# A change to a kernel

A Trainium2 kernel in raw Bass for eight cores. Each change is traced through the code before it is run; then its result is given, and at the end why.

## The inputs

From the reference program:

~~~python
D_MODEL = 1024
BATCH = 16
SEQ = 2048
DEPTH = 1
ATTN_Q_HEADS = 8
ATTN_KV_HEADS = 2
ATTN_HEAD_DIM = 64
WINDOW = 128
REL_BUCKETS = 32
REL_MAX_DIST = 128
DN_HEADS = 4
DN_HEAD_DIM = 128
DN_CONV = 4
DN_CHUNK = 64
D_FF = 2816
FFN_CONV = 3
RMS_EPS = 1e-6
L2_EPS = 1e-6
N_MOD = 6
NEG_INF = -1e30
ATTN_Q_DIM = ATTN_Q_HEADS * ATTN_HEAD_DIM
ATTN_KV_DIM = ATTN_KV_HEADS * ATTN_HEAD_DIM
DN_DIM = DN_HEADS * DN_HEAD_DIM
IN_SPLIT_SIZES = (ATTN_Q_DIM, ATTN_KV_DIM, ATTN_KV_DIM, 3 * DN_DIM, DN_DIM, DN_HEADS, DN_HEADS, D_MODEL, D_MODEL)
IN_DIM = sum(IN_SPLIT_SIZES)
def setup_inputs(seed: int = 0) -> dict:
    key = jax.random.key(seed)
    ks = jax.random.split(key, 22)
    f32 = jnp.float32
    L = DEPTH
    def normal(k, shape, scale):
        return jax.random.normal(k, shape, f32) * scale
    def gain(k, shape):
        return 1.0 + 0.05 * jax.random.normal(k, shape, f32)
    dt = jnp.exp(jax.random.uniform(ks[11], (L, DN_HEADS), f32, math.log(1e-3), math.log(1e-1)))
    return {
        'x': normal(ks[0], (BATCH, SEQ, D_MODEL), 1.0),
        'c': normal(ks[1], (BATCH, D_MODEL), 1.0),
        'ada_w': normal(ks[2], (L, D_MODEL, N_MOD * D_MODEL), 0.5 * D_MODEL ** -0.5),
        'ada_b': normal(ks[3], (L, N_MOD * D_MODEL), 0.02),
        'norm_mix_pre': gain(ks[4], (L, D_MODEL)),
        'norm_mix_post': gain(ks[5], (L, D_MODEL)),
        'norm_ffn_pre': gain(ks[6], (L, D_MODEL)),
        'norm_ffn_post': gain(ks[7], (L, D_MODEL)),
        'w_in': normal(ks[8], (L, D_MODEL, IN_DIM), D_MODEL ** -0.5),
        'dn_conv_w': normal(ks[9], (L, DN_CONV, 3 * DN_DIM), DN_CONV ** -0.5),
        'dn_a_log': jnp.log(jax.random.uniform(ks[10], (L, DN_HEADS), f32, 1.0, 16.0)),
        'dn_dt_bias': dt + jnp.log(-jnp.expm1(-dt)),
        'dn_norm_w': gain(ks[12], (L, DN_HEAD_DIM)),
        'attn_sinks': normal(ks[13], (L, ATTN_Q_HEADS), 1.0),
        'rel_bias': normal(ks[14], (REL_BUCKETS, ATTN_Q_HEADS), 0.5),
        'w_attn_branch': normal(ks[15], (L, ATTN_Q_DIM, D_MODEL), ATTN_Q_DIM ** -0.5),
        'w_dn_branch': normal(ks[16], (L, DN_DIM, D_MODEL), DN_DIM ** -0.5),
        'w_out': normal(ks[17], (L, D_MODEL, D_MODEL), D_MODEL ** -0.5),
        'ffn_w_up': normal(ks[18], (L, D_MODEL, 2 * D_FF), D_MODEL ** -0.5),
        'ffn_conv_w': normal(ks[19], (L, FFN_CONV, 2 * D_FF), FFN_CONV ** -0.5),
        'ffn_w_down': normal(ks[20], (L, D_FF, D_MODEL), D_FF ** -0.5),
    }
~~~

## The kernel

This version passes the check below. Parts that the changes do not touch are left out, as marked.

~~~python
import contextlib
import numpy as np
import concourse.bass as bass
import concourse.mybir as mybir
from concourse.bass_utils import run_bass_kernel_spmd
F32 = mybir.dt.float32
BF16 = mybir.dt.bfloat16
AF = mybir.ActivationFunctionType
ALU = mybir.AluOpType
AX = mybir.AxisListType
D = 1024
KC = 8
SEQ = 2048
NSEQ = 2
T = 512
NB = T // 128
NT = SEQ // T
NTILES = NSEQ * NT
# ... lines 19 to 24 left out
V_ADAB, V_NMP, V_NMPOST, V_NFP, V_NFPOST, V_DNC, V_FFC, V_DNW, NV = 0, 48, 56, 64, 72, 80, 128, 260, 261
C_ID, C_U, C_M2, C_J, NCONST = 0, 128, 256, 384, 512
NX = 384
NSLOT = 4
AHEAD = NSLOT - 1
def _t5_bucket(dist):
    dist = np.maximum(dist, 0)
    max_exact = 16
    scaled = np.log(np.maximum(dist, 1).astype(np.float32) / np.float32(max_exact)) / np.float32(np.log(128 / 16))
    large = max_exact + (scaled.astype(np.float32) * np.float32(16)).astype(np.int32)
    large = np.minimum(large, 31)
    return np.where(dist < max_exact, dist, large)
def _host_consts():
    c = np.zeros((128, NCONST), np.float32)
    i = np.arange(128)
    c[:, C_ID:C_ID + 128] = np.eye(128, dtype=np.float32)
    c[:, C_U:C_U + 128] = (i[:, None] <= i[None, :]).astype(np.float32)
    c[:, C_M2:C_M2 + 128] = np.where(i[None, :] < i[:, None], -BIG, 0.0)
    c[:, C_J:C_J + 128] = (i[:, None] + i[None, :] == 127).astype(np.float32)
    sel = np.zeros((33, NX), np.float32)
    for xx in range(NX):
        d = 255 - xx
        if 0 <= d < 128:
            sel[_t5_bucket(np.array(d)), xx] = 1.0
        else:
            sel[32, xx] = 1.0
    lm = np.zeros((128, 7 * 128), np.float32)
    for l in range(7):
        n = 1 << l
        m = ((i[:, None] // (2 * n)) == (i[None, :] // (2 * n))) & ((i[:, None] % (2 * n)) >= n) & ((i[None, :] % (2 * n)) < n)
        z = np.eye(128) - m
        lm[:, l * 128:(l + 1) * 128] = z.T if l == 0 else z
    return c, sel, lm
class Sig:
    def __init__(self, sem, marks):
        self.sem = sem
        self.marks = marks
        self.n = 0
    def up(self, mark):
        assert self.marks[self.n % len(self.marks)] == mark, (self.marks, self.n, mark)
        self.n += 1
        return self.sem, 1
    def at(self, mark, rnd=0):
        assert rnd >= 0
        return self.sem, rnd * len(self.marks) + self.marks.index(mark) + 1
class Sigs:
    def __init__(self, j, own, both):
        self.j = j
        self.own = {m: s for s in own for m in s.marks}
        self.both = {m: s for s in both for m in s.marks}
    def up(self, mark):
        return (self.own if mark in self.own else self.both)[mark].up(mark)
    def at(self, mark, n=0):
        return self.own[mark].at(mark, n) if mark in self.own else self.both[mark].at(mark, 2 * n + self.j)
class Met:
    def __init__(self, eng):
        self.eng = eng
        self.seen = {}
    def wait_ge(self, sem, value):
        if self.seen.get(sem.name, 0) < value:
            self.eng.wait_ge(sem, value)
            self.seen[sem.name] = value
def v3(u, a, b):
    return u[:, 0:a * b].rearrange("p (a b) -> p a b", a=a, b=b)
def r4(u):
    return u[:, 0:512].rearrange("p (h i) -> p h i", h=4)
def col4(c):
    return c.unsqueeze(2).to_broadcast([128, 4, 128])
DN_START = {0: 0, 1: 3, 2: 23, 3: 26}
DN_LAST = 22
def _mixin(base, extra, first=0):
    out = []
    for i, b in enumerate(base):
        out.append(b)
        if first <= i < first + len(extra):
            out += extra[i - first]
    for e in extra[max(0, len(base) - first):]:
        out += e
    return out
def _pn_chain(t, w):
# ... lines 105 to 134 stand in the diff
        s += [("up", t, pr, 0), ("up", t, pr, 1)]
    s.append(("hid", t))
    for oc in range(8):
        s += [("dw", t, oc, 0), ("dw", t, oc, 1)]
    return s
def _dn_rounds(t):
    out = []
    for rnd in range(max(DN_START.values()) + DN_LAST + 1):
        r = []
        for b in range(NB):
            p = rnd - DN_START[b]
            if 0 <= p <= DN_LAST:
                r.append(("dn", t, b, p))
        out.append(r)
    return out
def _sched():
    s = [("ada", 0), ("ada", 1), ("bias",), ("wc",)]
# ... lines 152 to 158 stand in the diff
        if rounds:
            k = 0
            for i, r in enumerate(rounds):
                s += r
                while k < len(ffn) * (i + 1) // len(rounds):
                    s.append(ffn[k])
                    k += 1
        else:
            s += ffn
        y2 = [[("y2", t - 1, b), ("p2", t - 1, b), ("out", t - 1, b)] + ([("xl", t + 1, b)] if t + 1 < NTILES else []) for b in range(NB)] if t else []
        if t == NTILES:
            s += [x for l in y2 for x in l]
# ... lines 171 to 192 stand in the diff
PE_AT = [0.25, 0.25, 0.25, 0.25, 0.5, 0.5, 0.55, 0.25]
PE_DN = {0: 0.6, 1: 0.9, 2: 0.5, 4: 0.25, 17: 0.25, 18: 0.25, 19: 0.75, 22: 0.25}
def _pe_us(st):
    if st[0] == "at":
        return PE_AT[st[3]]
    if st[0] == "dn":
        return PE_DN.get(st[3], 0.35 if 5 <= st[3] < 17 else 0.0)
    return PE_US.get(st[0], 0.0)
def _frags(eng, st):
    k = st[0]
    if k == "dn":
        two = {"ACT": lambda p: p == 1 or 5 < p < 16 and p % 4 == 0, "DVE": lambda p: p in (0, 2), "POOL": lambda p: p in (1, 2)}
        return [st + (i,) for i in range(2 if eng in two and two[eng](st[3]) else 1)]
    if eng == "ACT":
        if k == "up":
            return [st] + ([("ge",) + st[1:3]] if st[3] else [])
        if k == "at" and st[3] == 3:
            return [st, ("es",) + st[1:3]]
    if eng == "DVE":
        if k in ("pw", "p2"):
            return [("var", k) + st[1:], ("y", k) + st[1:]]
        if k == "at" and st[3] == 6:
            return [("den",) + st[1:3], st]
        if k == "g":
            return [st + (0,), st + (1,)]
    if eng == "POOL":
        if k in ("pw", "p2"):
            return [("pr", k) + st[1:], ("po", k) + st[1:]]
        if k == "up":
            return [("up",) + st[1:], ("hi",) + st[1:3]] if st[3] else []
    return [st]
def _lag(eng, f):
    t = LAGS.get(eng, {})
    if f[0] in ("at", "dn"):
        return t.get((f[0],) + f[3:], t.get(f[0], 0.0))
    if f[0] in ("var", "y", "pr", "po"):
        return t.get(f[:2], 0.0)
    if f[0] in ("up", "g") and len(f) > 2:
        return t.get((f[0], f[-1]), 0.0)
    return t.get(f[0], 0.0)
def _orders():
    o = {}
    for eng in ("PE", "ACT", "DVE", "POOL", "SP"):
        at, l = 0.0, []
        for i, st in enumerate(SCHED):
            for j, f in enumerate(_frags(eng, st)):
                l.append((at + _lag(eng, f), i, j, f))
# ... lines 240 to 246 stand in the diff
    if k == "q":
        return [(t, "q")]
    if k in ("k", "v"):
        return [(t, "kvg")]
    if k == "cvP":
        return [(t, ("dq", "dk", "dv")[st[2] // 4])]
    if k == "z":
        return [(t, "z")]
    if k in ("ma", "md"):
        return [(t, k + str(st[2] // 2))]
    if k == "wo":
        return [(t, "wo0"), (t, "wo1")]
    if k == "up":
        return [(t, f"up{st[2] // 2}")]
    if k == "dw":
        return [(t, f"dn{st[2] // 2}{st[3]}")]
    return []
UNITS = []
UNIT_NO = {}
for _st in ORDER["PE"]:
    for _u in _units_of(_st):
        if _u not in UNIT_NO:
            UNIT_NO[_u] = len(UNITS)
            UNITS.append(_u)
NAMES = []
for _t, _n in UNITS:
    if _n not in NAMES:
        NAMES.append(_n)
def _banks():
    pos = {"L": 0, "H": 0}
    bk = {}
    def one(ring):
        b = pos[ring] % 4 + (4 if ring == "H" else 0)
        pos[ring] += 1
        return b
    def pair(ring):
        pos[ring] += pos[ring] % 2
        b = pos[ring] % 4 + (4 if ring == "H" else 0)
        pos[ring] += 2
        return b
    for st in ORDER["PE"]:
        k = st[0]
        if k == "pnT":
            bk[st] = one("L" if st[2] else "H")
        elif k in ("q", "k", "v", "cvP", "cvN", "z", "up"):
            bk[st] = one("H")
        elif k == "dw":
            bk[st] = one("H") if st[3] == 0 else bk["dw", st[1], st[2], 0]
        elif k == "y2":
            bk[st] = pair("H")
        elif k in ("wo", "gw"):
            bk[st] = pair("L")
        elif k == "at":
            bk[st] = one("L")
        elif k in ("ma", "md"):
            bk[st] = (one("L"), one("L"))
    return bk
BANK = _banks()
DN_SEQ = ["gc", "k", "v", "gcb", "kk", "qk", "at"]
for _l in range(1, 6):
    DN_SEQ += [f"y{_l}", f"v{_l}", f"u{_l}"]
DN_SEQ += ["y6", "u6", "kS", "vn", "o", "su"]
DN_PAR = {n: i % 2 for i, n in enumerate(DN_SEQ)}
DN_PAR["yt"] = DN_PAR["su"]
PN_NO = {st: i for i, st in enumerate(s_ for s_ in SCHED if s_[0] == "pnA")}
PN_M = {}
for _st in SCHED:
    if _st[0] == "pnT" and (_st[1], _st[2]) not in PN_M:
        PN_M[_st[1], _st[2]] = len(PN_M)
PO_NO = {}
for _st in SCHED:
    if _st[0] in ("p2", "pw"):
        PO_NO[_st] = len(PO_NO)
SC_NO = {st: i for i, st in enumerate(s_ for s_ in SCHED if s_[0] == "at" and s_[3] < 4)}
SQ_NO = {st: i for i, st in enumerate(s_ for s_ in ORDER["ACT"] if s_[0] in ("pnA", "p2", "pw"))}
def build_program():
    nc = bass.Bass("TRN2", target_bir_lowering=False)
    def dram(name, shape, dt=F32, kind="ExternalInput"):
        return nc.dram_tensor(name, list(shape), dt, kind=kind).ap()
    x = dram("x", [NSEQ, SEQ, D])
    cT = dram("cT", [D, NSEQ])
    ada_w = dram("ada_w", [D, 6 * D])
    vecs = dram("vecs", [128, NV])
    rowc = dram("rowc", [1, 16])
    w_in = dram("w_in", [D, 4872])
    w_a = dram("w_a", [512, D])
    w_d = dram("w_d", [512, D])
    w_o = dram("w_o", [D, D])
    w_up = dram("w_up", [D, 2 * DFF])
    w_dn = dram("w_dn", [DFF, D])
    relb = dram("relb", [32, 8])
    consts = dram("consts", [128, NCONST])
    selc = dram("selc", [33, NX])
    lmask = dram("lmask", [128, 7 * 128])
    out = dram("out", [NSEQ, SEQ, D], kind="ExternalOutput")
    escr = dram("escr", [8, NX], kind="Internal")
    def wv(w, c0, n):
        return w[:, c0:c0 + n].rearrange("(kc p) n -> p kc n", p=128)
    unit_len = {n: 4096 for n in NAMES}
    unit_src = {}
    unit_src["q"] = [(lambda u, g=g, c=c: u[:, :].rearrange("p (kc c g h) -> p kc c g h", kc=8, c=4, g=2, h=64)[:, :, c, g, :],
                      wv(w_in, AQ + g * 256 + c * 64, 64)) for g in range(2) for c in range(4)]
    unit_src["kvg"] = [(lambda u: v3(u, 8, 264)[:, :, 0:256], wv(w_in, AK, 256)),
                       (lambda u: v3(u, 8, 264)[:, :, 256:264], wv(w_in, DBETA, 8))]
    unit_len["kvg"] = 8 * 264
    for nm, c0 in (("dq", DQ), ("dk", DK), ("dv", DV), ("z", DZ)):
        unit_src[nm] = [(lambda u: v3(u, 8, 512), wv(w_in, c0, 512))]
    for i in range(4):
        for nm, c0, w in (("ma", GA, w_a), ("md", GD, w_d)):
            unit_src[f"{nm}{i}"] = [(lambda u: v3(u, 12, 256)[:, 0:8, :], wv(w_in, c0 + 256 * i, 256)),
                                    (lambda u: v3(u, 12, 256)[:, 8:12, :], w[:, 256 * i:256 * (i + 1)].rearrange("(kc p) n -> p kc n", p=128))]
            unit_len[f"{nm}{i}"] = 12 * 256
    for hf in range(2):
        unit_src[f"wo{hf}"] = [(lambda u: v3(u, 8, 512), wv(w_o, hf * 512, 512))]
    for j in range(11):
        unit_src[f"up{j}"] = [(lambda u, two=two: u[:, :].rearrange("p (kc two n) -> p kc two n", kc=8, two=2, n=256)[:, :, two, :],
                               wv(w_up, two * DFF + 256 * j, 256)) for two in range(2)]
    for p in range(4):
        for hf in range(2):
            unit_src[f"dn{p}{hf}"] = [(lambda u: v3(u, 11, 256), w_dn[hf * 1408:(hf + 1) * 1408, p * 256:(p + 1) * 256].rearrange("(fc p) n -> p fc n", p=128))]
            unit_len[f"dn{p}{hf}"] = 11 * 256
    wsc = {n: dram("wsc_" + n, [128, unit_len[n]], BF16, kind="Internal") for n in NAMES}
    with contextlib.ExitStack() as st:
        def sb(name, n, dt=F32):
            return st.enter_context(nc.sbuf_tensor(name, [128, n], dt))
        cst = sb("cst", NCONST)
        ident = cst[:, C_ID:C_ID + 128]
        Umat = cst[:, C_U:C_U + 128]
        M2 = cst[:, C_M2:C_M2 + 128]
        Jm = cst[:, C_J:C_J + 128]
        identb = sb("identb", 128, BF16)[:, :]
        mk = v3(sb("mk", 7 * 128, BF16), 7, 128)
        ones1 = sb("ones1", 2, BF16)[:, 0:1]
        half16 = sb("half16", 48)
        phalf, mhalf, mone = half16[:, 0:16], half16[:, 16:32], half16[:, 32:48]
        vec = sb("vec", NV)
        rowb = sb("rowb", 16)
        nea = sb("nea", 4)[:, :]
        nsink = sb("nsink", 8)[:, :]
        cact = sb("cact", KC * NSEQ)
        cactb = v3(sb("cactb", KC * NSEQ, BF16), KC, NSEQ)
# ... lines 388 to 390 left out
        wc = [[sb(f"wc{w}{s}", KC) for s in range(NSEQ)] for w in range(2)]
# ... lines 392 to 401 left out
        uT = [v3(sb(f"uT{i}", KC * T, BF16), KC, T) for i in range(2)]
        wring = [sb(f"wr{i}", 4096, BF16) for i in range(NSLOT)]
        modv = [v3(sb(f"mod{v}", KC * NSEQ), KC, NSEQ) for v in range(6)]
# ... lines 405 to 428 left out
        m1 = v3(sb("m1", KC * T, BF16), KC, T)
# ... lines 430 to 438 left out
        for j in range(2):
            o = 14592 * j
            d = {n: r4(at_byte(rN, o + 1024 * i, 512, BF16)) for i, n in enumerate(names)}
# ... lines 442 to 444 left out
            for i, n in enumerate(["gc", "tail", "glb", "ss", "rs"]):
                d[n] = at_byte(rN, o + 14336 + 16 * i, 4, F32)
            dset.append(d)
# ... lines 448 to 456 left out
        y2T = v3(at_byte(rF, 0, 4096, F32), KC, T)
# ... lines 458 to 480 left out
        cast_of = {n: n[:2] + str(int(n[2]) // 2) if n[:2] in ("ma", "md") else n[:3] if n[:2] == "dn" else n for n in NAMES}
        cast_n = {c: 16 * sum(len(unit_src[n]) for n in NAMES if cast_of[n] == c) for c in set(cast_of.values())}
        d_cast = {c: sem("d_c_" + c) for c in sorted(cast_n)}
# ... lines 484 to 525 left out
        V_dn = [Sigs(j, [sig(f"v_dn{j}", "tail", "FE", "G", "V1", "z1", "u1", "z2", "z3", "u3", "z4", "z5", "u5", "z6", "R", "vn"),
                         sig(f"v_dy{j}", "ss", "t", "y1")], v_all) for j in range(2)]
# ... lines 528 to 535 left out
        def unit_done(u):
# ... lines 537 to 545 left out
            if n[:2] == "ma":
                return P_ma.at("b", t * 8 + 2 * int(n[2]) + 1)
            if n[:2] == "md":
                return P_md.at("g", t * 8 + 2 * int(n[2]) + 1)
            if n[:2] == "wo":
# ... lines 551 to 561 left out
        def first_of(t):
            return t % NT == 0
# ... lines 564 to 566 left out
        def resid_in(t, w_, b):
            if w_ == 0:
                return d_x[t % 2][b], 16 * (t // 2 + 1)
            return G_po.at("x", PO_NO["pw", t, b])
        block = st.enter_context(nc.Block())
        @block.tensor
        def _(pe):
# ... lines 574 to 585 left out
            def ada(v):
# ... lines 587 to 590 left out
                for part in range(2):
                    i4 = (2 * v + part) % 4
                    w.wait_ge(d_ada[i4], 16 * ((2 * v + part) // 4 + 1))
                    sl = v3(ada_s[i4], KC, 512)
                    pr = take(5 + part, V_ada.at(f"c{part}", v))
                    for kc in range(KC):
                        i = mm(out=pr[0:NSEQ, :], lhsT=cactb[:, kc, :], rhs=sl[:, kc, :], start=kc == 0, stop=kc == KC - 1)
# ... lines 598 to 613 left out
            def gw(which, s):
                n = 2 * s + which
                pg = take2(BANK["gw", which, s], A_gw.at("w", n))
                w.wait_ge(*V_gw.at("c", n))
                for k in range(KC):
                    i = mm(out=pg[:, k * 128:(k + 1) * 128], lhsT=gset[:, k:k + 1].to_broadcast([128, 128]), rhs=ident, start=True, stop=True)
                i.then_inc(*P_gw.up("w"))
            def pnT(t, w_, kc):
                m = PN_M[t, w_]
                n = m * 4 + kc // 2
                p = take(BANK["pnT", t, w_, kc], (V_u if kc % 2 else A_u).at("u", n))
                for b in range(NB):
                    w.wait_ge(*(V_xn if b % 2 else A_xn).at(f"x{b}", m))
                    i = pe.transpose(out=p[:, blk(b)], in_=xn[:, b, kc * 128:(kc + 1) * 128], identity=ident)
                i.then_inc(*P_pn.up("t"))
            def u_in(m, kc):
                w.wait_ge(*(V_u if kc % 2 else A_u).at("u", m * 4 + kc // 2))
            def proj(p, wu, c0, t, w_):
                m = PN_M[t, w_]
                for kc in range(KC):
                    u_in(m, kc)
                    i = mm(out=p, lhsT=wu[:, kc, c0:c0 + 128], rhs=uT[t % 2][:, kc, :], start=kc == 0, stop=kc == KC - 1)
# ... lines 636 to 644 left out
            def v_(t, i2):
                wk = v3(slot(t, "kvg"), 8, 264)
                p = take(BANK["v", t, i2], A_v.at("t", 2 * t + i2), V_v.at("d", 2 * t + i2))
                for b in (2 * i2, 2 * i2 + 1):
                    for kc in range(KC):
                        i = mm(out=p[:, (b % 2) * 136:(b % 2) * 136 + 136], lhsT=uT[t % 2][:, kc, blk(b)], rhs=wk[:, kc, 128:264], start=kc == 0, stop=kc == KC - 1)
                i.then_inc(*P_v.up("v"))
            def cvP(t, c):
                nm_ = ("dq", "dk", "dv")[c // 4]
                w.wait_ge(*unit_in(t, nm_))
                p = take(BANK["cvP", t, c], V_cv.at("ab"[c % 2] + "2", t * 6 + c // 2))
                proj(p, v3(slot(t, nm_), 8, 512), (c % 4) * 128, t, 0).then_inc(*P_cv.up("c"))
            def cvN(t, c):
                n8 = t * 8 + c
                p = take(BANK["cvN", t, c], V_ss.at("s", n8))
# ... lines 660 to 663 left out
            def z(t, b):
# ... lines 665 to 667 left out
                for kc in range(KC):
                    i = mm(out=p, lhsT=uT[t % 2][:, kc, blk(b)], rhs=wz[:, kc, :], start=kc == 0, stop=kc == KC - 1)
                i.then_inc(*P_z.up("z"))
            def at(t, b, i_):
# ... lines 672 to 699 left out
                elif i_ == 6:
# ... lines 701 to 704 left out
                    for h in range(8):
                        for ik, kb in enumerate(kbs):
# ... lines 707 to 715 left out
            def dn(t, b, ph, _part):
# ... lines 717 to 778 left out
                elif ph == 17:
                    p = bank("kS", VD.at("R", n))
                    w.wait_ge(*GN.at("qd", n))
                    if first_of(t) and b == 0:
                        w.wait_ge(*G_zd.at("sb", t // NT))
# ... lines 784 to 813 left out
            def ma(t, c):
                n = t * 8 + c
                bg, bb = BANK["ma", t, c]
                w.wait_ge(*unit_in(t, f"ma{c // 2}"))
                wu = v3(slot(t, f"ma{c // 2}"), 12, 256)
# ... lines 819 to 824 left out
                for kc in range(4):
                    i = mm(out=p, lhsT=wu[:, 8 + kc, c0:c0 + 128], rhs=yaT[:, kc, :], start=kc == 0, stop=kc == 3)
                i.then_inc(*P_ma.up("b"))
            def md(t, c):
                n = t * 8 + c
                bb, bg = BANK["md", t, c]
                w.wait_ge(*unit_in(t, f"md{c // 2}"))
                wu = v3(slot(t, f"md{c // 2}"), 12, 256)
# ... lines 833 to 837 left out
                for kc in range(4):
                    i = mm(out=p, lhsT=wu[:, 8 + kc, c0:c0 + 128], rhs=ydT[:, kc, :], start=kc == 0, stop=kc == 3)
# ... lines 840 to 842 left out
            def wo(t, b):
                for hf in range(2):
                    w.wait_ge(*unit_in(t, f"wo{hf}"))
                w.wait_ge(*G_md.at("m", t * 8 + 7))
                p = take2(BANK["wo", t, b], V_po.at("y", PO_NO["pw", t, b]))
                for hf in range(2):
                    wo_ = v3(slot(t, f"wo{hf}"), 8, 512)
                    for kc in range(KC):
                        i = mm(out=p[:, 512 * hf:512 * hf + 512], lhsT=m1[:, kc, blk(b)], rhs=wo_[:, kc, :], start=kc == 0, stop=kc == KC - 1)
                    i.then_inc(*P_wo.up(f"h{hf}"))
            def up(t, pr, two):
                n = t * NPAIR + pr
                w.wait_ge(*unit_in(t, f"up{pr // 2}"))
                wu = slot(t, f"up{pr // 2}")[:, :].rearrange("p (kc two n) -> p kc two n", kc=8, two=2, n=256)
# ... lines 857 to 861 left out
            def dw(t, oc, hf):
# ... lines 863 to 865 left out
                if hf == 0:
                    p = take(BANK["dw", t, oc, 0], (V_yd if oc % 2 else A_yd).at("y", t * 4 + oc // 2))
                else:
                    p = ps[BANK["dw", t, oc, 0]]
# ... lines 870 to 881 left out
            steps = {"ada": ada, "bias": bias_, "gw": gw, "pnT": pnT, "q": q, "k": k_, "v": v_, "cvP": cvP, "cvN": cvN, "z": z, "at": at, "dn": dn,
                     "ma": ma, "md": md, "wo": wo, "up": up, "dw": dw, "y2": y2}
            for kind, *a in ORDER["PE"]:
                if kind in steps:
                    steps[kind](*a)
        @block.scalar
        def _(act):
# ... lines 889 to 897 left out
            def gw(which, s):
                n = 2 * s + which
                if s:
                    w.wait_ge(*V_po.at("y", PO_NO["p2" if which else "pw", NT * s - 1, NB - 1]))
                w.wait_ge(*P_gw.at("w", n))
                fn(out=(g2w if which else g1w)[:, :], in_=ps2(BANK["gw", which, s]), func=AF.Copy).then_inc(*A_gw.up("w"))
# ... lines 904 to 923 left out
            def pnT(t, w_, kc):
                if kc % 2 == 0:
                    m, s = PN_M[t, w_], t // NT
                    w.wait_ge(*P_pn.at("t", 8 * m + kc))
                    w.wait_ge(*V_set.at("wc"))
                    fn(out=uT[t % 2][:, kc, :], in_=ps[BANK["pnT", t, w_, kc]], func=AF.Identity, bias=modv[3 * w_][:, kc, s:s + 1],
                       scale=wc[w_][s][:, kc:kc + 1]).then_inc(*A_u.up("u"))
# ... lines 931 to 942 left out
            def g_(t):
# ... lines 944 to 947 left out
            def cvP(t, c):
# ... lines 949 to 957 left out
                p = ps[BANK["cvP", t, c]]
                fn(out=cvp[(c // 2) % 3][:, c % 2, :], in_=p, func=AF.Copy, scale=vc(V_DNC, 36 + c))
                fn(out=hdn[:, c, :], in_=p[:, T - 3:T], func=AF.Copy).then_inc(*A_cv.up("c"))
            def cvS(t, c):
# ... lines 962 to 1031 left out
            def ma(t, c):
# ... lines 1033 to 1036 left out
                fn(out=sg[c % 2], in_=ps[BANK["ma", t, c][0]], func=AF.Tanh, scale=0.5).then_inc(*A_ma.up("s"))
            def md(t, c):
# ... lines 1039 to 1044 left out
                fn(out=sg[c % 2], in_=ps[BANK["md", t, c][1]], func=AF.Tanh, scale=0.5).then_inc(*A_md.up("s"))
            def post(kind, t, b):
                n = PO_NO[kind, t, b]
                if kind == "pw":
# ... lines 1049 to 1056 left out
                fn(out=jk, in_=ps2(BANK["wo" if kind == "pw" else "y2", t, b]), func=AF.Square, accum_out=po_ss[n % 2][:, :]).then_inc(*A_sq.up("q"))
# ... lines 1058 to 1081 left out
            def dw(t, oc, hf):
                if hf and oc % 2 == 0:
                    w.wait_ge(*P_dw.at("b", t * 8 + oc))
                    fn(out=y2T[:, oc, :], in_=ps[BANK["dw", t, oc, 0]], func=AF.Copy).then_inc(*A_yd.up("y"))
            steps = {"ada": ada, "bias": bias_, "gw": gw, "pnA": pnA, "pnB": pnB, "pnT": pnT, "q": q, "k": k_, "v": v_, "g": g_, "cvP": cvP, "cvS": cvS, "z": z,
                     "at": at, "dn": dn, "ma": ma, "md": md, "up": up, "ge": gelu, "es": es_, "dw": dw}
            for kind, *a in ORDER["ACT"]:
                if kind in steps:
                    steps[kind](*a)
                elif kind in ("pw", "p2"):
                    post(kind, *a)
        @block.vector
        def _(dve):
            w = Met(dve)
            tt, ts, stt, cp = dve.tensor_tensor, dve.tensor_scalar, dve.scalar_tensor_tensor, dve.tensor_copy
            def ada(v):
                if v == 0:
# ... lines 1099 to 1106 left out
                    cp(out=cactb, in_=v3(cact, KC, NSEQ)).then_inc(*V_set.up("cactb"))
# ... lines 1108 to 1112 left out
                tt(out=modv[v], in0=v3(ps[4], KC, NSEQ), in1=vec[:, V_ADAB + 8 * v:V_ADAB + 8 * v + 8].unsqueeze(2).to_broadcast([128, KC, NSEQ]), op=ALU.add).then_inc(*V_ada.up("mod"))
# ... lines 1114 to 1132 left out
            def gw(which, s):
# ... lines 1134 to 1157 left out
            def pnT(t, w_, kc):
                if kc % 2:
                    m, s = PN_M[t, w_], t // NT
                    w.wait_ge(*P_pn.at("t", 8 * m + kc))
# ... lines 1162 to 1164 left out
                    ts(out=uT[t % 2][:, kc, :], in0=ps[BANK["pnT", t, w_, kc]], scalar1=wc[w_][s][:, kc:kc + 1], scalar2=modv[3 * w_][:, kc, s:s + 1],
# ... lines 1166 to 1174 left out
            def g_(t, part):
# ... lines 1176 to 1186 left out
            def cvP(t, c):
# ... lines 1188 to 1190 left out
                acc, p = cvp[(c // 2) % 3], ps[BANK["cvP", t, c]]
# ... lines 1192 to 1200 left out
            def cvN(t, c):
# ... lines 1202 to 1206 left out
                ts(out=ssc[:, :, c], in0=ps[BANK["cvN", t, c]][:, 0:NB], scalar1=L2_EPS, scalar2=None, op0=ALU.add).then_inc(*V_ss.up("s"))
            def ss(t):
# ... lines 1209 to 1257 left out
            def dn(t, b, ph, part):
# ... lines 1259 to 1315 left out
                elif ph == 20:
                    w.wait_ge(*AD.at("sq", n))
                    dve.tensor_reduce(out=S["ss"], in_=S["F"], axis=AX.X, op=ALU.add).then_inc(*VD.up("ss"))
                    w.wait_ge(*VD.at("ss", n))
                    w.wait_ge(*V_eq.at("e", t))
                    stt(out=S["ss"], in0=S["ss"], scalar=1.0 / 128.0, in1=eqc[:, b, :], op0=ALU.mult, op1=ALU.add).then_inc(*VD.up("t"))
# ... lines 1322 to 1325 left out
            def ma(t, c):
# ... lines 1327 to 1329 left out
                stt(out=m1[:, c, :], in0=sg[c % 2], scalar=1.0, in1=ps[BANK["ma", t, c][1]], op0=ALU.add, op1=ALU.mult).then_inc(*V_ma.up("m"))
            def md(t, c):
# ... lines 1332 to 1334 left out
                stt(out=sg[c % 2], in0=sg[c % 2], scalar=1.0, in1=ps[BANK["md", t, c][0]], op0=ALU.add, op1=ALU.mult).then_inc(*V_md.up("m"))
# ... lines 1336 to 1342 left out
            def post(kind, t, b):
                n = PO_NO[kind, t, b]
                r = po_r[n % 2]
                w.wait_ge(*A_gw.at("w", 2 * (t // NT) + (kind == "p2")))
# ... lines 1347 to 1349 left out
                stt(out=yt[n % 2], in0=ps2(BANK["wo" if kind == "pw" else "y2", t, b]), scalar=r[:, 0:1], in1=(g2w if kind == "p2" else g1w)[:, :],
# ... lines 1351 to 1365 left out
            def dw(t, oc, hf):
                if hf and oc % 2:
                    w.wait_ge(*P_dw.at("b", t * 8 + oc))
                    cp(out=y2T[:, oc, :], in_=ps[BANK["dw", t, oc, 0]]).then_inc(*V_yd.up("y"))
            steps = {"ada": ada, "bias": bias_, "wc": wc_, "gw": gw, "pnA": pnA, "pnB": pnB, "pnT": pnT, "v": v_, "g": g_, "cvP": cvP, "cvN": cvN, "ss": ss,
                     "at": at, "den": den_, "dn": dn, "var": var, "y": post, "ma": ma, "md": md, "up": up, "dw": dw}
            for kind, *a in ORDER["DVE"]:
                if kind in steps:
                    steps[kind](*a)
        @block.gpsimd
        def _(pool):
# ... lines 1377 to 1382 left out
            def ada_load(v):
                for part in range(2):
                    i4 = (2 * v + part) % 4
                    pool.dma_start(out=v3(ada_s[i4], KC, 512), in_=wv(ada_w, v * 1024 + part * 512, 512)).then_inc(d_ada[i4], 16)
            def adal(v):
                if v == 2:
                    w.wait_ge(*P_pn.at("t", KC - 1))
# ... lines 1390 to 1399 left out
            def zd(t):
# ... lines 1401 to 1411 left out
            def cd(t):
                if first_of(t):
                    w.wait_ge(*G_zd.at("hd", t // NT))
# ... lines 1415 to 1437 left out
            def cf(t):
                w.wait_ge(*G_cd.at("d8", t))
                if first_of(t):
                    w.wait_ge(*G_zf.at("h", t // NT))
# ... lines 1442 to 1454 left out
            def cvS(t, c):
# ... lines 1456 to 1463 left out
            def ss(t):
# ... lines 1465 to 1473 left out
            def hal(t):
# ... lines 1475 to 1477 left out
            def dn(t, b, ph, part):
# ... lines 1479 to 1481 left out
                if ph == 0:
                    w.wait_ge(*VD.at("gc", n))
                    if n:
                        w.wait_ge(*VD.at("ss", n - 1))
# ... lines 1486 to 1511 left out
                elif ph == 17:
                    w.wait_ge(*AD.at("glb", n))
                    if first_of(t) and b == 0:
                        w.wait_ge(*G_zd.at("s", t // NT))
# ... lines 1516 to 1518 left out
                elif ph == 20:
                    w.wait_ge(*VD.at("t", n))
                    tt(out=S["rs"], in0=S["ss"], in1=mhalf[:, 0:4], op=ALU.pow).then_inc(*GN.up("rs"))
# ... lines 1522 to 1525 left out
            def md(t, c):
# ... lines 1527 to 1557 left out
            steps = {"adal": adal, "zd": zd, "cd": cd, "zf": zf, "cf": cf, "pnA": pnA, "cvS": cvS, "ss": ss, "hal": hal, "dn": dn, "md": md, "pr": rstd, "po": post, "up": up, "hi": hid1}
            for kind, *a in ORDER["POOL"]:
                if kind in steps:
                    steps[kind](*a)
        @block.sync
        def _(sp):
            w = Met(sp)
            nxt = [0]
            def xrow(a, t, b):
                s, ti = divmod(t, NT)
                return a[s, ti * T + b * 128:ti * T + (b + 1) * 128, :]
            def xl(t, b):
# ... lines 1570 to 1587 left out
            sp.dma_start(out=v3(cact, KC, NSEQ), in_=cT.rearrange("(kc p) s -> p kc s", p=128)).then_inc(d_vec, 16)
            for b in range(NB):
                xl(0, b)
# ... lines 1591 to 1597 left out
            for b in range(NB):
                xl(1, b)
            for stp in ORDER["SP"]:
# ... lines 1601 to 1603 left out
                if stp[0] == "xl":
                    xl(*stp[1:])
                elif stp[0] == "out":
                    out_(*stp[1:])
            for b in range(NB):
                w.wait_ge(d_o[b], 16 * NTILES)
# ... lines 1610 to 1636 left out
def kernel(**inputs):
# ... lines 1638 to 1650 left out
    for c in range(n):
        m = dict(shared)
        m.update(_layout_inputs(inputs, c))
        in_maps.append(m)
    res = run_bass_kernel_spmd(nc, in_maps, core_ids=list(range(n)))
    return np.concatenate([np.asarray(r["out"]) for r in res.results], axis=0).astype(np.float32)
~~~

## The check

Each version is built for the chip and then run in the instruction-level simulator with its race detector on. The run must end, and the outputs must be finite and agree with the reference within bounds. A version can fail by a data race, a semaphore race, a deadlock, NaN or inf, wrong values, a read of memory that it has not written, or a refusal by the build. The simulator fills memory that was never written with NaN and refuses most reads of bytes that still belong to an earlier tile.

## Change 1, to the kernel above

~~~diff
--- before.py
+++ after.py
@@ -105,30 +105,31 @@
     a = [("pnA", t, w, b) for b in range(NB)]
     b_ = [("pnB", t, w, b) for b in range(NB)]
     return [[a[0]], [a[1], b_[0]], [a[2], b_[1]], [a[3], b_[2]], [b_[3]]]
-def _proj(t, pn):
-    s = [("zd", t)] if t % NT == 0 else []
-    s.append(("cd", t))
-    head = [("q", t, c) for c in range(4)] + [("k", t), ("v", t, 0), ("v", t, 1), ("g", t)]
-    body = []
-    for gi in range(NB):
-        if gi < 3:
-            for i in range(4):
-                body += [("cvP", t, 4 * gi + i), ("at", t, gi, i)]
-            body += [("cvS", t, 4 * gi + i) for i in range(4)]
-        else:
-            body += [("z", t, i) for i in range(4)]
-            body += [("at", t, gi, i) for i in range(4)]
-        body += [("at", t, gi, 4), ("at", t, gi, 5)]
-        if gi < 2:
-            body += [("cvN", t, 4 * gi + i) for i in range(4)]
-        if gi == 2:
-            body.append(("ss", t))
-        body += [("at", t, gi, 6), ("at", t, gi, 7)]
-    body.append(("hal", t))
-    if pn is not None:
-        head = _mixin(head, _pn_chain(pn, 1))
-        body = _mixin(body, [[("pnT", pn, 1, kc)] for kc in range(KC)])
-    return s + head + body
+def _weave(*streams):
+    l = [(x, i, j, st) for i, s_ in enumerate(streams) for j, (x, st) in enumerate(s_)]
+    return [x[3] for x in sorted(l, key=lambda x: x[:3])]
+def _spread(steps, first, last):
+    n = max(len(steps) - 1, 1)
+    return [(first + (last - first) * i / n, st) for i, st in enumerate(steps)]
+def _attn(t, first, step):
+    s = []
+    for b in range(NB):
+        x = first + step * b
+        s += [(x + step * i / 5, ("at", t, b, i)) for i in range(4)]
+        s += [(x + step * 1.05, ("at", t, b, 4)), (x + step * 1.08, ("at", t, b, 5)), (x + step * 1.32, ("at", t, b, 6)), (x + step * 1.5, ("at", t, b, 7))]
+    return sorted(s, key=lambda x: x[0])
+def _conv(t):
+    c = []
+    for g_ in range(12):
+        c.append(("cvP", t, g_))
+        if g_ % 2:
+            c += [("cvS", t, g_ - 1), ("cvS", t, g_)]
+        if 4 <= g_ and g_ % 2 == 0 and g_ - 4 < 8:
+            c += [("cvN", t, g_ - 4), ("cvN", t, g_ - 3)]
+    return c + [("ss", t)]
+def _proj(t):
+    head = ([("zd", t)] if t % NT == 0 else []) + [("cd", t)] + [("q", t, c) for c in range(4)] + [("k", t), ("v", t, 0), ("v", t, 1), ("g", t)]
+    return head + _weave(_spread(_conv(t), 0, 60), _attn(t, 2, 16), _spread([("z", t, i) for i in range(4)], 62, 76)) + [("hal", t)]
 def _ffn(t):
     s = []
     for pr in range(NPAIR):
@@ -152,7 +153,7 @@
     s += [x for l in _pn_chain(0, 0) for x in l]
     s += [("pnT", 0, 0, kc) for kc in range(KC)]
     s += [("adal", 2), ("adal", 3)]
-    s += _proj(0, None)
+    s += _proj(0)
     for t in range(NTILES + 1):
         rounds = _dn_rounds(t) if t < NTILES else []
         ffn = _ffn(t - 1) if t else [("ada", 2), ("adal", 4), ("ada", 3), ("adal", 5), ("ada", 4), ("ada", 5)]
@@ -171,22 +172,26 @@
             break
         if t % NT == 1:
             s.append(("gw", 1, t // NT))
-        ma = [("ma", t, c) for c in range(8)]
+        nx = t + 1 < NTILES
         e = []
         for l in y2:
             e += [l, []]
-        s += _mixin(ma, e)
+        s += _mixin([("ma", t, c) for c in range(8)], e)
         if t % NT == 0:
             s += [("gw", 0, t // NT), ("zf", t)]
-        nx = t + 1 < NTILES
-        s += _mixin([("md", t, c) for c in range(8)], _pn_chain(t + 1, 0) if nx else [], 2)
-        wo = [("wo", t, b) for b in range(NB)]
-        s += _mixin(wo, [[("pw", t, b)] + ([("pnT", t + 1, 0, 2 * b), ("pnT", t + 1, 0, 2 * b + 1)] if nx else []) for b in range(NB)])
-        s.append(("cf", t))
-        if nx:
-            s += _proj(t + 1, t)
-        else:
-            s += [x for l in _pn_chain(t, 1) for x in l] + [("pnT", t, 1, kc) for kc in range(KC)]
+        md = [("md", t, c) for c in range(8)]
+        wo = []
+        for b in range(NB):
+            wo += [("wo", t, b), ("pw", t, b)]
+        if not nx:
+            s += md + wo + [("cf", t)] + [x for l in _pn_chain(t, 1) for x in l] + [("pnT", t, 1, kc) for kc in range(KC)]
+            continue
+        n = t + 1
+        s += _mixin(md[:4], _pn_chain(n, 0)) + [("pnT", n, 0, kc) for kc in range(KC)]
+        head = ([("zd", n)] if n % NT == 0 else []) + [("cd", n)] + [("q", n, c) for c in range(4)] + [("k", n), ("v", n, 0), ("v", n, 1), ("g", n)]
+        s += _weave(_spread(md[4:], 0.0, 7.0), _spread(head, 0.5, 16.0), _spread(wo, 20.0, 50.0), _spread([("cf", t)] + [x for l in _pn_chain(t, 1) for x in l], 34.0, 58.0),
+                    _spread([("pnT", t, 1, kc) for kc in range(KC)], 64.0, 75.0), _spread(_conv(n), 14.0, 62.0), _attn(n, 22.0, 13.0), _spread([("z", n, i) for i in range(4)], 64.0, 78.0))
+        s.append(("hal", n))
     return s
 SCHED = _sched()
 PE_US = {"pnT": 0.45, "q": 1.72, "k": 1.72, "v": 0.95, "cvP": 1.72, "cvN": 0.25, "z": 1.72, "ma": 2.6, "md": 2.6, "wo": 3.45, "up": 1.72, "dw": 2.36, "y2": 0.9}
@@ -240,7 +245,7 @@
             at += _pe_us(st)
         o[eng] = [x[3] for x in sorted(l, key=lambda x: x[:3])]
     return o
-LAGS = {}
+LAGS = {"SP": {"out": 12.0, "xl": 14.0}}
 ORDER = _orders()
 def _units_of(st):
     k, t = st[0], st[1] if len(st) > 1 else None
~~~

### Trace

**1. The hunks.**
- Hunk 1 replaces `_proj(t, pn)` by `_weave`, `_spread`, `_attn`, `_conv` and `_proj(t)`. It reorders `cvP/cvS/cvN/ss`, `at`, `z`. This touches the L and H bank rings, `cvp` and the weight units.
- Hunk 2 calls `_proj(0)`.
- Hunk 3 rebuilds the tail of each tile. The pn chain of tile n=t+1 is mixed into `md` 0..3, and its `pnT` comes after them. Then `md` 4..7, head(n), `wo/pw`, `cf(t)` with chain (t,1), `pnT(t,1)`, conv, attention and `z` are woven. This touches `uT`, `wring`, the Pool order and `UNITS`.
- Hunk 4 delays `out` by 12 and `xl` by 14 in SP's order only. No instruction body, shape or buffer size changes.

**2. Woven positions, middle tile (n % 4 not 0).**
- `md4..7`: 0, 2.33, 4.67, 7.
- Head, 9 items, step 1.94: `cd(n)` 0.5, `q` 2.44 to 8.25, `k` 10.19, `v` 12.13 and 14.06, `g` 16.
- `wo`: 20, 28.57, 37.14, 45.71. `pw`: 24.29, 32.86, 41.43, 50.
- `cf(t)` 34; `pnA(t,1)`: 37, 40, 46, 52; `pnB`: 43, 49, 55, 58; `pnT(t,1)` 64 to 75.
- Conv, 33 items, step 1.5: `cvP0` 14, `cvP3` 21.5, `cvP4` 26, `cvP7` 39.5, `cvP8` 44, `cvP11` 57.5, `ss` 62.
- `z`: 64 to 78.
- The `pnA(t,1,b)` positions all follow `pw(t,b)`.

**3. Can the four weight slots wedge?** Order of first use: md0, md1, md2, q, md3, kvg, dq, wo0, wo1, dk, dv, z, up0. The unit four places on needs the earlier one finished.
- dk needs kvg (done 14.06); dv needs dq (21.5, before 44); z needs wo0 (45.71, before 64); up0 needs wo1 (45.71). Each falls before the dependent's first use.
- With three ahead, SP reaching wo1 at 20 would wait for wo0 until 45.71. dk and dv precede z in unit order, so they would already be queued for PE.
- The loader's own lines (1570-1587, 1601-1603) are left out. On the printed constants no cycle appears.

**4. Does the SP delay strand `xl`?** `pnA(n,0,3)` needs `xl(n,3)`, recorded after `y2` of block 3, then plus 14. After that mark PE has `ma7` (2.6) and `md0..3` (10.4), to 13.0; `pnT(n,0,*)` runs to 16.6, `md4` starts at 16.6, and `q0` follows `md5` near 21.8. So `xl` at 14 is reached on SP before the q step, whose lookahead would want md2 finished. Loads reached earlier need at most md0 or md1, which PE finishes before those transposes. For t=0, `xl(1,b)` is in the SP prologue. No cycle here.

**5. Is `uT` overwritten early?** `uT[t%2]` is read by the projections in `ma` and `md`; `md7` sits at 7 and `pnT(t,1)` at 64. ACT and DVE wait on `P_pn.at("t", 8 * m + kc)`. The Trainium skill's TensorE page says matmuls complete in program order, so that transpose's completion covers the earlier `md` matmuls. `pnT(n,0)` goes to the other buffer, last read by `up(t-1)`, earlier in the schedule. `PN_M` still counts (n,0) and then (t,1). Ordered.

**6. Convolution ring and marks.** `cvp[(c // 2) % 3]` has three pairs. `cvS` for a pair immediately follows its second `cvP`, so at most two pairs are in play before the third is reused. `cvN` 0..7 stays ascending, matching `n8`. The `a2`/`b2` alternation by `c % 2` is unchanged. `wo` and `pw` stay in order, so `PO_NO` matches. These close.

**7. Attention overlap.** Around block 0: `at(0,3)` 29.8, `at(1,0)` 35, `at(0,4)` 35.65, `at(0,5)` 36.04, `at(1,1)` 37.6, `at(0,6)` 39.16, `at(0,7)` 41.5. So block 1's first score step now precedes block 0's steps 4 to 7, on every engine. If a score buffer were released only by `at(0,6)`, ACT in `at(1,0)` could wait on work queued behind it. `SC_NO` numbers steps 0..3 separately, and steps 4..7 of successive blocks never overlap (41.5 against 48.65). The bodies (672-699, 707-715) and the buffer counts are left out. This remains open as a possible cycle.

**8. Pool order of `cd` and `cf`.** Before: `cf(t)` was appended, then `_proj(t + 1, t)` started with `cd(t+1)`. Pool order was `cd(0) … cf(0), cd(1) … cf(1), cd(2)`. After: `cd(n)` is at 0.5 and `cf(t)` at 34, so Pool order is `cd(0) … cd(1) … cf(0)`. This inversion happens in every tile with a successor, from t=0.

What ties the two? `cf` begins `w.wait_ge(*G_cd.at("d8", t))`. `cf` is the FFN halo step, and its input history comes from `up`; DN-conv halo results are not an obvious operand. A four-tap convolution with three halo columns takes six products and three sums, nine operations, which fits marks d0..d8. So d8 looks like the last operation of `cd`, and the wait looks like protection of scratch that both steps use. Lines 1415-1437 and 1442-1454 are left out, so the sharing is an inference.

**9. Following that inference.** Under the old order the last user of the scratch before `cd(t+1)` was `cf(t)`, immediately in front of it. A guard matching the d8 wait would have `cd(t+1)` wait for the last mark of `cf(t)`. Under the new order, at t=0:
- Pool reaches `cd(1)` and waits for `cf(0)`.
- `cf(0)` is queued behind `cd(1)` in the same Pool stream.
- The increment can never arrive.

PE would stop at the tile-1 convolution, then at the other waits. That would hold on every schedule, since the Pool stream is fixed.

**10. If no such guard exists.** Then `cf(t)` waits for round t of d8 while the latest `cd` is round t+1: a stale wait. The Trainium skill's GPSIMD page says consecutive Pool instructions are not a barrier between cores. The many Pool steps between 0.5 and 34, such as `cvS(n)` waiting on other engines, may order d8 of round t+1 anyway. That would leave at most a data race, and perhaps nothing.

**11. Other Pool pairs.** `zf(t)` remains before `cf(t)`, and `zd(n)` before `cd(n)`. `hal(n)` stays after all of conv(n), and the next `cd` follows it. In-order.

**12. Weighing.** Slots, `xl`, `uT` and the convolution ring show no cycle on the printed lines. The remaining dangers are the inversion of `cd(t+1)` and `cf(t)`, whose printed d8 wait encodes the old order, and the attention overlap. Both would show as engines waiting for ever, and the first would be met in the first tile. The left-out bodies keep this short of proof. The forecast is a deadlock, with passing the next likeliest, if the two steps share nothing in the reverse direction.

Verdict before the run: it deadlocks (chance of passing: 37 in 100).

### Result

The version deadlocked.

~~~text
DeadlockException: Deadlock detected!
simulate(): machine quiescent with 5 timeline(s) still parked — deadlock:
  Core 0: PE waits for DVE, DVE waits for PE.
  Core 0: PE is stuck at I-1946 (EventSemaphore, just before kernel.py:693): v_po (Sem240) is 2 and must be >= 3. DVE I-24102 (TensorScalarPtr, kernel.py:1355) would add 1, but comes 12 instructions after I-24090, where DVE is stuck; 61 more instructions would add to it.
  Core 0: DVE is stuck at I-24090 (EventSemaphore, just before kernel.py:1231): p_sc (Sem189) is 22 and must be >= 23. PE I-1948 (Matmult, kernel.py:693) would add 1, but comes 2 instructions after I-1946, where PE is stuck; 105 more instructions would add to it.
  Core 0: SP is stuck at I-32882 (EventSemaphore, just before kernel.py:1588): p_wo (Sem237) is 6 and must be >= 7. PE I-1982 (Matmult, kernel.py:856) would add 1, but comes 36 instructions after I-1946, where PE is stuck; 57 more instructions would add to it.
  Core 0: PL is stuck at I-30179 (EventSemaphore, just before kernel.py:1468): a_cs (Sem181) is 18 and must be >= 19. ACT I-18374 (Activation, kernel.py:968) would add 1, but comes 4 instructions after I-18370, where ACT is stuck; 77 more instructions would add to it.
  Core 0: ACT is stuck at I-18370 (EventSemaphore, just before kernel.py:984): v_sc (Sem190) is 66 and must be >= 69. DVE I-24092 (TensorTensor, kernel.py:1231) would add 1, but comes 2 instructions after I-24090, where DVE is stuck; 317 more instructions would add to it.
~~~

## Trying a fix

PE waits for `v_po` 3, the `y` of `pw(0,2)`; DVE waits for `p_sc` 23, the score step `at(1,1,2)`. The weave gives `wo(0,2)` 37.14 and `pw(0,2)` 41.43. `wo` takes two of the four L banks; `at(1,1,1)` at 37.6 and `at(1,0,6)` at 39.16 take the others, so `at(1,1,2)` at 40.2 wraps onto the pair. Its release follows that same step on DVE: a cycle. The fourth pair fails likewise: 45.71 to 50 holds `at(1,2,0)`, `at(1,1,4)`, `at(1,1,5)`. `_spread(wo, 20.0, 50.0)` set this off. Each `pw` must share its `wo`'s place; this keeps every `wo` and the attention overlap. Trace step 10's stale `d8` wait in `cf` is the other printed place where order moved; it should count `cd(t+1)`.

~~~diff
--- before.py
+++ after.py
@@ -190,5 +190,5 @@
         s += _mixin(md[:4], _pn_chain(n, 0)) + [("pnT", n, 0, kc) for kc in range(KC)]
         head = ([("zd", n)] if n % NT == 0 else []) + [("cd", n)] + [("q", n, c) for c in range(4)] + [("k", n), ("v", n, 0), ("v", n, 1), ("g", n)]
-        s += _weave(_spread(md[4:], 0.0, 7.0), _spread(head, 0.5, 16.0), _spread(wo, 20.0, 50.0), _spread([("cf", t)] + [x for l in _pn_chain(t, 1) for x in l], 34.0, 58.0),
+        s += _weave(_spread(md[4:], 0.0, 7.0), _spread(head, 0.5, 16.0), [(20.0 + 60.0 * (i // 2) / 7, st) for i, st in enumerate(wo)], _spread([("cf", t)] + [x for l in _pn_chain(t, 1) for x in l], 34.0, 58.0),
                     _spread([("pnT", t, 1, kc) for kc in range(KC)], 64.0, 75.0), _spread(_conv(n), 14.0, 62.0), _attn(n, 22.0, 13.0), _spread([("z", n, i) for i in range(4)], 64.0, 78.0))
         s.append(("hal", n))
@@ -1442,5 +1442,5 @@
                 pool.memset(ap=hff, constant=0.0).then_inc(*G_zf.up("h"))
             def cf(t):
-                w.wait_ge(*G_cd.at("d8", t))
+                w.wait_ge(*G_cd.at("d8", min(t + 1, NTILES - 1)))
                 if first_of(t):
                     w.wait_ge(*G_zf.at("h", t // NT))
~~~

Each `y` now stands on DVE directly behind its `wo`, before any later step can take the pair, so the L ring cannot close this cycle. Positions of `wo`, and therefore `UNITS` and the slot order, stay. The new `d8` count comes from a `cd` already earlier in Pool's stream, so that wait can be met. The remaining risk is a race in left-out bodies, where `cd` now precedes `cf` or buffers overlay, and faults in later tiles that the deadlock hid. Passing is more likely than not. Chance of passing: 66 in 100.

The patched version passed the check.

The run confirms that joining `pw` to `wo` ends the deadlock in the simulator; the version was not run on a chip. It cures the fault and gives up the 4.29 between each pair. "Each `pw` must share its `wo`'s place" is too strong: a place before the third L take would do. The `d8` wait is not "the other printed place where order moved", for the weave moves many steps. That `cf` "should count `cd(t+1)`" guesses at left-out lines; neither that hunk nor the fourth pair was tested alone.

## Why change 1 failed

A take of a PSUM bank waits for the release of its last holder, so that release may not stand, on an engine that runs in order, behind a step that waits, directly or through other engines, for the taker; here that step is the taker's own consumer. The old `_mixin(wo, ...)` put each `pw` directly behind its `wo`, with no `at` between. A chip would hang too: the Trainium skill's TensorE page has matmuls start in program order, with VectorE strict FIFO.

The trace in hindsight. The forecast of a deadlock was right, but by a wrong cause: steps 8, 9 and 12 chose `cd`/`cf`, on left-out bodies.

Step 9, "The increment can never arrive", is false: Pool is stuck in its `cvS` (the change adds 5 lines above, so 1468 is the first listing's 1463). The `a_cs` count it awaits comes from an ACT `cvS` queued behind ACT's own `at(1,1,2)`. At one count for each `cvS`, 19 is 12+7, which is `cvS(1,6)` at 41, past `cd(1)` (0.5) and `cf(0)` (34). Step 9's "PE would stop at the tile-1 convolution" is false too: PE stopped in an attention step. Step 12's "the first would be met in the first tile" falls with it.

Step 2 had printed the places of `wo` and `pw`, and step 7 those of some of the `at` steps, though not `at(1,1,2)`; the L ring named in step 1 was never walked. The patched version keeps both the order of `cd` before `cf` and step 7's overlap, so neither deadlocks by itself in the simulator; the overlap did supply one of the three takes, `at(1,0,6)`.

To carry over. When a schedule separates a PSUM producer from its evacuation, count the bank takes placed between them. If one wraps onto the producer's bank, check that the evacuating engine does not reach, before the evacuation, a step that waits, directly or through other engines, for that taker or for anything queued behind it.
